# A change to a kernel

A Trainium2 kernel in raw Bass. Each change is traced through the code before it is run; then its result is given, and at the end why.

## The inputs

From the reference program:

~~~python
D_MODEL = 1024
BATCH = 1
SEQ = 1024
DEPTH = 2
CHUNK = 64
N_EVEN = (DEPTH + 1) // 2
N_ODD = DEPTH // 2
A_HEADS = 8
A_KV_HEADS = 2
A_HEAD_DIM = 64
A_WINDOW = 128
A_WIN_CHUNKS = A_WINDOW // CHUNK
ROPE_THETA = 10000.0
B_HEADS = 4
B_HEAD_DIM = 128
B_CONV = 4
NORM_EPS = 1e-6
C_WIDTH = D_MODEL
C_HEADS = 4
C_BLOCK = C_WIDTH // C_HEADS
C_CONV = 4
C_EXP = 8.0
N_GROUPS = 4
EXPERTS_PER_GROUP = 8
N_EXPERTS = N_GROUPS * EXPERTS_PER_GROUP
TOP_K_INNER = 2
D_EXPERT = 512
MOE_BLOCK = 128
DN_ALPHA = (2.0 * DEPTH) ** 0.25
DN_BETA = (8.0 * DEPTH) ** -0.25
LN_EPS = 1e-5
A_Q = A_HEADS * A_HEAD_DIM
A_KV = A_KV_HEADS * A_HEAD_DIM
B_W = B_HEADS * B_HEAD_DIM
HYB_IN = A_Q + 2 * A_KV + 4 * B_W + 2 * B_HEADS
HYB_MIX = A_Q + B_W
HYB_SPLITS = [A_Q, A_Q + A_KV, A_Q + 2 * A_KV, A_Q + 2 * A_KV + 3 * B_W,
              A_Q + 2 * A_KV + 4 * B_W, A_Q + 2 * A_KV + 4 * B_W + B_HEADS]
kernel_name = "hybrid_swa_deltanet_rglru_hmoe"
F32 = jnp.float32
~~~

The reference program's inputs, by name, type and shape:

~~~text
x: float32 [1, 1024, 1024]
positions: int32 [1, 1024]
hyb_w_in: float32 [1, 1024, 2824]
hyb_sinks: float32 [1, 8]
hyb_conv_w: float32 [1, 4, 1536]
hyb_a_log: float32 [1, 4]
hyb_dt_bias: float32 [1, 4]
hyb_norm_g: float32 [1, 128]
hyb_w_out: float32 [1, 1024, 1024]
rec_w_in: float32 [1, 1024, 2048]
rec_conv_w: float32 [1, 4, 1024]
rec_conv_b: float32 [1, 1024]
rec_w_a: float32 [1, 4, 256, 256]
rec_b_a: float32 [1, 1024]
rec_w_x: float32 [1, 4, 256, 256]
rec_b_x: float32 [1, 1024]
rec_lambda: float32 [1, 1024]
rec_w_out: float32 [1, 1024, 1024]
moe_rg_w: float32 [2, 1024, 4]
moe_rg_b: float32 [2, 4]
moe_re_w: float32 [2, 1024, 32]
moe_re_b: float32 [2, 32]
moe_w_gate: float32 [2, 32, 1024, 512]
moe_w_up: float32 [2, 32, 1024, 512]
moe_w_down: float32 [2, 32, 512, 1024]
ln_g: float32 [2, 2, 1024]
ln_b: float32 [2, 2, 1024]
~~~

## The kernel

This version passes the check below. Parts that the changes do not touch are left out, as marked.

~~~python
from contextlib import ExitStack
import numpy as np
import concourse.bass as bass
from concourse import mybir
from concourse.alu_op_type import AluOpType as ALU
ACT = mybir.ActivationFunctionType
F32 = mybir.dt.float32
F32R = mybir.dt.float32r
I32 = mybir.dt.int32
AX = mybir.AxisListType.X
P = 128
SEQ = 1024
D = 1024
NT = SEQ // P
KC = D // P
HALF = 512
# ... lines 17 to 25 left out
F = 512
# ... lines 27 to 31 left out
PIECE = 2048
RAW, EARLY, SPLIT = 6, 3, 4
# ... lines 34 to 71 left out
    def __init__(self, eng, sem, base=0):
        self.eng, self.sem, self.base, self.n = eng, sem, base, 0
# ... lines 74 to 77 left out
def program(nc, a, out):
    ctx = ExitStack()
    with ctx:
        def sb(name, shape, dt=F32, scope=ctx):
            return scope.enter_context(nc.sbuf_tensor(name, shape, dt))
        def sb_both(name, shape, scope=ctx):
            with ExitStack() as passing:
                plain = sb(name, shape, scope=passing)
            return plain, sb(name + "_r", shape, F32R, scope=scope)
        stage_sems = []
        def sem(name):
            stage_sems.append(nc.alloc_semaphore(name))
            return stage_sems[-1]
# ... lines 91 to 94 left out
        h_dram = nc.dram_tensor("h_rows", (SEQ, D), F32, kind="Internal").ap()
        y_dram = nc.dram_tensor("expert_rows", (2 * SEQ, D), F32, kind="Internal").ap()
        ps = ctx.enter_context(nc.psum_tensor("ps", [P, 8, HALF], F32))
        h, h_r = sb_both("h", [P, NT, D])
        hT, hT_r = sb_both("hT", [P, KC, SEQ])
        cst = sb("cst", [P, N_CONST])
        rows = sb("rows", [P, N_ROW])
        gates = sb("gates", [P, 2, NT])
        src_idx = sb("src_idx", [P, TABLE], I32)
        dst_idx = sb("dst_idx", [P, TABLE], I32)
        ctl = sb("ctl", [1, TABLE + 1], I32)
# ... lines 106 to 118 stand in the diff
                raw = sb(f"raw{layer}", [P, EARLY, PIECE], scope=experts)
                landed = [sem(f"landed{layer}{slot}") for slot in range(RAW)]
# ... lines 121 to 127 stand in the diff
        self.nc, self.a, self.sb, self.sem = nc, a, sb, sem
        self.sb_both, self.h_r, self.hT_r = sb_both, h_r, hT_r
        self.ps, self.h, self.hT, self.cst, self.rows = ps, h, hT, cst, rows
        self.gates, self.src_idx, self.dst_idx, self.ctl = gates, src_idx, dst_idx, ctl
# ... lines 132 to 145 left out
def hybrid(m):
    nc, a, sb, sem = m.nc, m.a, m.sb, m.sem
# ... lines 148 to 150 left out
    scope = ExitStack()
    with scope:
        z = sb("z", [P, NT, HALF], scope=scope)
        bkq = sb("bkq", [P, 2, B_HEADS, SEQ], scope=scope)
        vb, vb_r = m.sb_both("vb", [P, NT, B_HEADS, P], scope=scope)
# ... lines 156 to 164 left out
        inner = ExitStack()
        with inner:
            qT = sb("qT", [P, 4, SEQ], scope=inner)
            kT = sb("kT", [P, SEQ], scope=inner)
# ... lines 169 to 174 left out
def project(m, qT, kT, v_tok, z, bkq, vb, vb_r, beta, g_raw):
    nc, a, sb, sem, ps, hT = m.nc, m.a, m.sb, m.sem, m.ps, m.hT
    scope = ExitStack()
    with scope:
        w_vs, w_vs_r = m.sb_both("w_vs", [P, KC, P + 8], scope=scope)
        w_z = sb("w_z", [P, KC, HALF], scope=scope)
        w_ch, w_lo = m.sb_both("w_ch", [P, 2, KC, P], scope=scope)
        x_rest = sb("x_rest", [P, 2, SEQ], F32R, scope=scope)
        conv_w = sb("conv_w", [P, 12, CONV], scope=scope)
        x_hi = ([m.h_r[:, 3 + c, :] for c in range(5)] + [x_rest[:, c, :] for c in range(2)]
                + [w_vs_r[:].rearrange("p c f -> p (c f)")[:, 0:SEQ]])
# ... lines 186 to 191 left out
        raw = sb("raw", [P, 2, CONV - 1 + SEQ], scope=scope)
# ... lines 193 to 200 left out
        s_w = [sem(f"w_ch_in{j}") for j in range(2)]
        proj, evac, post, fin = sem("projected"), sem("evacuated"), sem("posted"), sem("finished")
        conv, silu = sem("convolved"), sem("activated")
# ... lines 204 to 206 left out
        PI = float(np.float32(3.1415925))
        with nc.Block() as block:
            @block.sync
            def _(sp):
                sp.dma_start(w_vs[:], a["w_vs"]).then_inc(s_wv, 16)
                for q in range(4):
                    cols = slice(2 * q * P, 2 * (q + 1) * P)
                    sp.dma_start(hT[:, :, cols], a["xT"][:, :, cols]).then_inc(s_x[q], 16)
# ... lines 215 to 219 left out
                for n in range(N_CH):
                    if n >= 2:
                        sp.wait_ge(proj, 2 * NT + n - 1)
                    sp.dma_start(w_ch[:, n % 2], a["w_ch"][n]).then_inc(s_w[n % 2], 16)
            @block.tensor
            def _(pe):
                pe.wait_ge(s_wv, 16)
                for g in range(2 * NT):
                    t = g % NT
                    w, n = (w_vs, P + 8) if g < NT else (w_z, HALF)
# ... lines 230 to 238 left out
                    mm.then_inc(proj, 1)
                def main(n):
                    pe.wait_ge(w_split, n + 1)
                    pe.wait_ge(evac, 2 * NT if n < 2 else 2 * NT + n - 1)
                    for c in range(KC):
                        if n == 0:
                            pe.wait_ge(x_split, c + 1)
                        for u in range(2):
                            cols = slice(u * HALF, (u + 1) * HALF)
                            mm = three(pe, ps[:, 2 * (n % 2) + u, :], (w_hi(n)[:, c, :], w_lo[:, n % 2, c, :]),
                                       (x_hi[c][:, cols], x_lo[:, c, cols]), c == 0, c == KC - 1)
                    mm.then_inc(proj, 1)
                def after(n):
# ... lines 252 to 260 left out
                    if n < 13:
                        lhs = m.c(C_PERM) if n < N_QK else m.c(C_ONES)
                        for u in range(2):
                            rhs = (raw[:, n % 2, CONV - 1 + u * HALF:CONV - 1 + (u + 1) * HALF] if n < N_QK
                                   else sq[:, n % 2, u * HALF:(u + 1) * HALF])
# ... lines 266 to 277 left out
            def _(act):
                steps = Steps(act, s_act)
                def take_w(n):
                    act.wait_ge(s_w[n % 2], 16 * (n // 2 + 1))
                    if n >= LATER:
                        act.wait_ge(fin, N_QK)
                    act.activation(w_hi(n), w_ch[:, n % 2], ACT.Copy).then_inc(w_taken, 1)
                for g in range(2 * NT):
                    t = g % NT
                    if g == NT:
                        for q in range(4):
                            act.wait_ge(s_x[q], 16)
                        for c in range(KC - 1):
                            act.activation(x_hi[c], hT[:, c, :], ACT.Copy).then_inc(x_taken, 1)
                        act.wait_ge(proj, NT)
                        act.activation(x_hi[KC - 1], hT[:, KC - 1, :], ACT.Copy).then_inc(x_taken, 1)
                        take_w(0)
                        take_w(1)
                    act.wait_ge(proj, g + 1)
                    if g < NT:
                        steps.link(act.activation(v_tok[:, t, :], ps[:, g % 4, 0:P], ACT.Copy))
                        act.activation(small[:, t, :], ps[:, g % 4, P:P + 8], ACT.Copy).then_inc(evac, 1)
# ... lines 300 to 316 left out
                for n in range(N_CH):
                    act.wait_ge(proj, 2 * NT + n + 1)
                    if n >= N_QK + 2:
                        act.wait_ge(conv, n - 1 - N_QK)
                    elif n >= 2:
                        act.wait_ge(fin, n - 1)
                    act.activation(raw[:, n % 2, CONV - 1:].rearrange("p (u f) -> p u f", u=2),
                                   ps[:, 2 * (n % 2):2 * (n % 2) + 2, :], ACT.Copy).then_inc(evac, 1)
# ... lines 325 to 328 left out
                    if n >= N_QK:
                        act.wait_ge(conv, n - N_QK + 1)
# ... lines 331 to 337 left out
            def _(v):
# ... lines 339 to 350 left out
                for k, dst in enumerate((sin, cos)):
# ... lines 352 to 359 left out
                    last = v.tensor_scalar(dst, dst, PI, -PI, ALU.min, ALU.max)
                    if k:
                        last.then_inc(ang, 1)
# ... lines 363 to 370 left out
                def split_w(n):
                    v.wait_ge(w_taken, n + 1)
                    take_low(v, w_lo[:, n % 2], w_ch[:, n % 2], w_hi(n)).then_inc(w_split, 1)
                split_w(0)
                split_w(1)
                v.wait_ge(proj, 2 * NT)
                for c in range(KC):
                    v.wait_ge(x_taken, c + 1)
                    take_low(v, x_lo[:, c, :], hT[:, c, :], x_hi[c]).then_inc(x_split, 1)
# ... lines 380 to 406 left out
                for n in range(N_CH):
                    if n >= N_QK:
# ... lines 409 to 418 left out
                        ins.then_inc(conv, 1)
# ... lines 420 to 424 left out
def attention(m, qT, kT, v_tok, z, inverse, joins):
    nc, sb, sem, ps, hT = m.nc, m.sb, m.sem, m.ps, m.hT
    scope = ExitStack()
    C = P // 2
    with scope:
# ... lines 430 to 436 left out
        s_dve, s_v, before = sem("att_dve"), sem("att_v_back"), sem("att_v_zero")
        raw = lambda t: ps[:, 2 * (t % 2):2 * (t % 2) + 2, :].rearrange("p b (h w) -> p (b h) w", w=P)
        with nc.Block() as block:
# ... lines 440 to 461 left out
            def _(pe):
                def scores(t):
                    if t >= 2:
                        pe.wait_ge(expd, t - 1)
                    for i in range(4):
                        for g in range(A_KV):
                            b = 64 * g
                            for half in range(2):
# ... lines 470 to 475 left out
                                else:
                                    first = t * P - C + C * half
# ... lines 478 to 538 left out
            def _(act):
# ... lines 540 to 551 left out
                def copy_p(t):
# ... lines 553 to 555 left out
                    act.activation(pT[:, t % 2].rearrange("p h w -> p (h w)"), ps[:, 4:6, :].rearrange("p b f -> p (b f)"),
                                   ACT.Copy).then_inc(p_out, 1)
                def copy_y(t):
                    act.wait_ge(mixed, t + 1)
                    act.activation(hT[:, 0:4, t * P:(t + 1) * P], ps[:, 6 + t % 2, :].rearrange("p (c w) -> p c w", w=P),
                                   ACT.Copy).then_inc(y_done, 1)
# ... lines 562 to 568 left out
SUB = 32
def delta_keys(m, bkq, kbg, kg, attnT, beta, g_raw, Gc, glast, at_dram, bt_dram, s_sys):
    nc, sb, sem, ps = m.nc, m.sb, m.sem, m.ps
    scope = ExitStack()
    H = B_HEADS
    with scope:
# ... lines 575 to 588 left out
        with nc.Block() as block:
# ... lines 590 to 622 left out
            def _(act):
                act.wait_ge(b_turned, 1)
                act.activation(bT[:], ps[0:NT * H, 7, 0:P], ACT.Copy).then_inc(bt_out, 1)
                act.wait_ge(gc_out, 1)
                act.activation(bg[:], Gc[:], ACT.Exp).then_inc(bg_exp, 1)
                for t in range(NT):
# ... lines 629 to 640 left out
                    act.activation(ends[:, j], g[:, :, P - 1], ACT.Copy).then_inc(gexp, 1)
# ... lines 642 to 682 left out
            def _(sp):
                sp.wait_ge(bt_out, 1)
                sp.dma_start(bt_dram, bT[:]).then_inc(s_sys, 16)
                for t in range(NT):
                    sp.wait_ge(at_out, t + 1)
                    for b in range(P // SUB):
                        rows = slice(SUB * b, SUB * (b + 1))
                        cols = slice(t * P + SUB * b, t * P + SUB * (b + 1))
                        sp.dma_start(at_dram[t, :, b].rearrange("h j i -> j h i"), bkq[rows, 0, :, cols]).then_inc(s_sys, 16)
class Inverse:
    def __init__(self, m, scope, at_dram, bt_dram, t_dram, s_sys, s_inv):
        sb, sem = m.sb, m.sem
# ... lines 695 to 716 left out
    def eliminate(self, v, steps, j):
        rows, cols = SUB - 1 - j, j + 1
# ... lines 719 to 763 left out
def delta_net(m, z, bkq, vb, kbg, kg, attnT, beta, glast, joins):
    nc, sb, sem, ps, hT = m.nc, m.sb, m.sem, m.ps, m.hT
    scope = ExitStack()
    H = B_HEADS
    PAIRS = NT // 2
    with scope:
# ... lines 770 to 792 left out
        with nc.Block() as block:
# ... lines 794 to 946 left out
            def _(act):
                act.wait_ge(zeroed, 1)
                def copy_uw(t):
# ... lines 950 to 953 left out
                    act.activation(wT[:, j], bank(XB(t)), ACT.Copy)
                    act.activation(u[:, j], bank(TB(t)), ACT.Copy).then_inc(uw_out, 1)
# ... lines 956 to 965 left out
                def copy_y(t):
                    act.wait_ge(y_turned, t + 1)
                    act.activation(hT[:, 4:8, span(t)], bank(YB), ACT.Copy).then_inc(y_done, 1)
                for p in range(PAIRS + 1):
                    join, use = stages(p)
                    for t in use:
                        rms(t)
                    for t in join:
# ... lines 974 to 993 stand in the diff
        s_dve, ax_mm, ax_out, decays, scanned = sem("r_dve"), sem("ax_mm"), sem("ax_out"), sem("r_decays"), sem("scanned")
# ... lines 995 to 1000 stand in the diff
        with nc.Block() as block:
            @block.gpsimd
            def _(pool):
                for c in range(KC):
                    pool.wait_ge(ax_out, 2 * c + 2)
                    pool.tensor_tensor(i[:, c % 2, :], i[:, c % 2, :], xr[:, c, :], ALU.mult).then_inc(driven, 1)
# ... lines 1007 to 1015 stand in the diff
                    if n == 3:
                        sp.dma_start(w_ax[:], a["w_ax"]).then_inc(s_ax, 16)
                    if n in (KC, KC + 1):
                        for t in range(0, 6) if n == KC else range(6, NT):
                            sp.wait_ge(row_ready, t + 1)
                            sp.dma_start(m.h_dram[t * P:(t + 1) * P, :], m.h[:, t, :]).then_inc(rows_stored[t // 6], 16)
            @block.tensor
            def _(pe):
                def project_chunk(n):
# ... lines 1025 to 1028 left out
                    for c in range(KC):
                        if n == 0:
                            pe.wait_ge(x_split, c + 1)
                        for hf in range(2):
                            cols = slice(hf * HALF, (hf + 1) * HALF)
                            mm = three(pe, ps[:, 2 * j + hf, :], (w_hi[:, j, c, :], w_lo[:, j, c, :]),
                                       (x_hi[:, c, cols], x_lo[:, c, cols]), c == 0, c == KC - 1)
# ... lines 1036 to 1062 stand in the diff
                take_w(1)
                act.wait_ge(lam_in, 1)
                act.activation(rate[:, 1, :], rate[:, 1, :], ACT.Exp, scale=-1.0).then_inc(lam_exp, 1)
                act.wait_ge(zero, 1)
                for n in range(KC):
                    act.wait_ge(proj, n + 1)
                    if n >= 2:
                        act.wait_ge(conv, n - 1)
# ... lines 1071 to 1076 stand in the diff
                    n, j = KC + c, c % 2
                    for x, dst in enumerate((r, i)):
                        act.wait_ge(ax_mm, 2 * c + x + 1)
                        if c >= 2:
                            act.wait_ge(scanned, c - 1)
                        act.activation(dst[:, j, :].rearrange("p (u f) -> p u f", u=2), ps[:, 4 + 2 * x:6 + 2 * x, :],
                                       ACT.Sigmoid, bias=vec[:, 5 + x, c:c + 1]).then_inc(ax_out, 1)
# ... lines 1084 to 1089 stand in the diff
                    if c == 5:
                        act.wait_ge(conv, KC)
                    act.activation(gate[:, c, :].rearrange("p (u f) -> p u f", u=2), ps[:, 2 * j:2 * j + 2, :],
                                   ACT.Gelu_apprx_tanh).then_inc(evac, 1)
                    if n + 2 < N:
                        take_w(n + 2)
            @block.vector
            def _(v):
                steps = Steps(v, s_dve)
                v.memset(raw[:, :, 0:CONV - 1], 0.0).then_inc(zero, 1)
# ... lines 1100 to 1105 stand in the diff
                    take_low(v, x_lo[:, c, :], hT[:, c, :], x_hi[:, c, :]).then_inc(x_split, 1)
                split_w(1)
                v.wait_ge(s_vec, 16)
                lam = vec[:, 7, :]
                steps.link(v.tensor_scalar(rate[:, 0, :], lam, -1.0, None, ALU.mult))
# ... lines 1111 to 1116 left out
                for n in range(KC):
                    v.wait_ge(evac, n + 1)
                    dst = xr[:, n, :]
                    steps.link(v.tensor_scalar(dst, raw[:, n % 2, 0:SEQ], vec[:, 0, n:n + 1], vec[:, 4, n:n + 1],
                                               ALU.mult, ALU.add))
                    for k in range(1, CONV):
                        ins = v.scalar_tensor_tensor(dst, raw[:, n % 2, k:k + SEQ], vec[:, k, n:n + 1], dst,
# ... lines 1124 to 1126 left out
                    ins.then_inc(conv, 1)
                    split_w(n + 2)
                    for t in ROWS.get(n, ()):
                        if t == 0:
                            v.wait_ge(s_ln, 16)
# ... lines 1132 to 1137 stand in the diff
                    v.tensor_tensor(gate[:, c, :], gate[:, c, :], den[:, c % 2, :], ALU.mult).then_inc(gated, 1)
                v.wait_ge(rows_stored[1], 16 * 2)
                for c in range(KC):
                    j = c % 2
                    s, hc = root[:, j, :], den[:, j, :]
                    v.wait_ge(decays, c + 1)
                    if c >= 2:
# ... lines 1145 to 1150 stand in the diff
                    v.wait_ge(rooted, c + 1)
                    steps.link(v.tensor_tensor(i[:, j, :], i[:, j, :], s, ALU.mult))
                    v.tensor_tensor_scan(hc, r[:, j, :], i[:, j, :], 0.0, ALU.mult, ALU.add).then_inc(scanned, 1)
                    if KC + c + 2 < N:
                        split_w(KC + c + 2)
                gate_chunk(KC - 1)
def idle(m, pe, bank, n):
    for _ in range(n):
        pe.matmul(m.ps[:, bank, :], m.c(C_ID), m.cst[:, 0:HALF], start=True, stop=True)
def three(pe, out, lhs, rhs, start, stop):
    pe.matmul(out, lhs[0], rhs[0], start=start, stop=False)
    pe.matmul(out, lhs[0], rhs[1], start=False, stop=False)
    return pe.matmul(out, lhs[1], rhs[0], start=False, stop=stop)
def take_low(v, low, whole, high):
    return v.tensor_tensor(low, whole, high.bitcast(F32), ALU.subtract)
class LayerNorm:
# ... lines 1167 to 1172 left out
    def statistics(self, v, steps, t):
        x, st = self.h[:, t, :], self.stats[:, t % 2]
        v.bn_stats(st[:, 0:6], x[:, 0:HALF])
        steps.link(v.bn_stats(st[:, 6:12], x[:, HALF:]))
# ... lines 1177 to 1196 left out
class Route:
    def __init__(self, m, layer, scope):
        sb = lambda x, shape: m.sb(f"{x}_rt{layer}", shape, scope=scope)
# ... lines 1200 to 1206 left out
def mix_and_route(m, layer, raw, landed, y, route):
    nc, a, sb, sem, ps, h, hT, cst = m.nc, m.a, m.sb, m.sem, m.ps, m.h, m.hT, m.cst
    scope = ExitStack()
    n_ = lambda x: f"{x}_o{layer}"
    with scope:
        w_out, w_lo = m.sb_both(n_("w_out"), [P, KC, D], scope=scope)
        w_hi = sb(n_("w_out_hi"), [P, KC, D], F32R, scope=scope)
        y_in, y_hi, y_lo, spent = y
        if y_hi is None:
            spent, y_hi = m.sb_both(n_("y_hi"), [P, KC, SEQ], scope=scope)
        ln = sb(n_("ln"), [P, 2, D], scope=scope)
# ... lines 1218 to 1227 left out
        s_w = [sem(n_(f"w_in{q}")) for q in range(4)]
        y_taken, y_split, w_taken, w_split = (sem(n_(x)) for x in ("y_taken", "y_split", "w_taken", "w_split"))
        proj, summed, varied, rooted, scaled = (sem(n_(x)) for x in ("proj", "summed", "varied", "rooted", "scaled"))
# ... lines 1231 to 1236 left out
        LOW, HIGH = slice(0, KC // 2), slice(KC // 2, KC)
        span = lambda t: slice(t * P, (t + 1) * P)
        LAST = NT - 1
# ... lines 1240 to 1243 left out
        BATCHES = [slice(0, 4), slice(4, 7), slice(7, 8)]
        LG, RK = slice(0, 4 * ROUTES), slice(4 * ROUTES, 4 * (ROUTES + EXPERTS))
# ... lines 1246 to 1248 left out
        with nc.Block() as block:
            @block.gpsimd
            def _(pool):
                pool.wait_ge(s_ln, 32)
                for t in range(NT):
                    pool.wait_ge(gained, t + 1)
                    pool.tensor_tensor(h[:, t, :], h[:, t, :], ln[:, 1, :], ALU.add).then_inc(ready, 1)
            @block.sync
            def _(sp):
                for q in range(4):
                    sp.dma_start(w_out[:, 2 * q:2 * q + 2, :], a["w_out"][layer][:, 2 * q:2 * q + 2, :]).then_inc(s_w[q], 16)
                sp.dma_start(ln[:], a["ln"][layer, 0].partition_broadcast(P)).then_inc(s_ln, 16)
                sp.dma_start(ln_col[:], a["ln_col"][layer]).then_inc(s_ln, 16)
                sp.dma_start(w_route[:], a["w_route"][layer]).then_inc(s_wr, 16)
                residual = a["x"] if layer == 0 else m.h_dram
                sp.dma_start(h[:], residual.rearrange("(t p) d -> p t d", p=P)).then_inc(s_h, 16)
                for k in range(EARLY):
                    load_piece(sp, m, layer, 0, k, raw[:, k, :], landed[k])
# ... lines 1267 to 1271 left out
            def _(pe):
                def project(t, hf, chunks):
                    cols = slice(hf * HALF, (hf + 1) * HALF)
                    for c in chunks:
                        if t == 0 and hf == 0:
                            pe.wait_ge(w_split, c + 1)
                        mm = three(pe, ps[:, 2 * (t % 2) + hf, :], (y_hi[:, c, span(t)], y_lo[:, c, span(t)]),
                                   (w_hi[:, c, cols], w_lo[:, c, cols]), c == 0, c == KC - 1)
                        if c == KC - 1:
                            mm.then_inc(proj, 1)
# ... lines 1282 to 1303 left out
                def rank(k):
                    pe.wait_ge(chosen, k + 1)
                    first = BATCHES[k].start
# ... lines 1307 to 1359 left out
            def _(v):
# ... lines 1361 to 1363 left out
                for kind, n in order:
                    if kind == "y":
                        v.wait_ge(y_taken, n + 1)
                        take_low(v, y_lo[:, :, span(n)], y_in[:, :, span(n)], y_hi[:, :, span(n)]).then_inc(y_split, 1)
                    else:
                        v.wait_ge(w_taken, n + 1)
                        take_low(v, w_lo[:, n, :], w_out[:, n, :], w_hi[:, n, :]).then_inc(w_split, 1)
                v.wait_ge(s_ln, 32)
                v.wait_ge(s_h, 16)
                def normalise(t):
                    st = stats[:, t % 2]
                    for hf in range(2):
# ... lines 1376 to 1379 left out
                        v.wait_ge(proj, 2 * t + hf + 1)
                        v.scalar_tensor_tensor(x, x, ALPHA, ps[:, 2 * (t % 2) + hf, :], ALU.mult, ALU.add).then_inc(summed, 1)
                        v.wait_ge(summed, 2 * t + hf + 1)
# ... lines 1383 to 1392 left out
                def gain(t):
# ... lines 1394 to 1396 left out
                    v.tensor_tensor(by_block(h[:, t, :]), xn[t], by_block(ln[:, 0, :]), ALU.mult).then_inc(gained, 1)
                def shift(t):
                    v.wait_ge(gained, t + 1)
                    v.tensor_tensor(h[:, t, :], h[:, t, :], ln[:, 1, :], ALU.add).then_inc(ready, 1)
# ... lines 1401 to 1482 left out
            def _(act):
                for kind, n in order:
                    if kind == "y":
                        act.activation(y_hi[:, :, span(n)], y_in[:, :, span(n)], ACT.Copy).then_inc(y_taken, 1)
                    else:
                        act.wait_ge(s_w[n // 2], 16)
                        act.activation(w_hi[:, n, :], w_out[:, n, :], ACT.Copy).then_inc(w_taken, 1)
# ... lines 1490 to 1511 left out
class Overflow:
    def __init__(self, m, layer, route, scope):
        sb = lambda x, shape: m.sb(f"{x}_ov{layer}", shape, scope=scope)
        sem = lambda x: m.sem(f"{x}_ov{layer}")
# ... lines 1516 to 1545 left out
    def assign(self, v):
# ... lines 1547 to 1560 left out
        first, hi, bl, used, rank = (self.k[:, n, :] for n in range(5))
# ... lines 1562 to 1600 left out
    def gate(self, v):
# ... lines 1602 to 1608 left out
def expert_blocks(m, layer, raw, landed, route):
    nc, a, sb, sem, ps, cst, hT = m.nc, m.a, m.sb, m.sem, m.ps, m.cst, m.hT
    scope = ExitStack()
    n_ = lambda x: f"{x}_e{layer}"
    with scope:
        more = sb(n_("raw_more"), [P, RAW - EARLY - 1, PIECE], scope=scope)
        w_hi = sb(n_("w_hi"), [P, SPLIT, PIECE], F32R, scope=scope)
        w_lo = sb(n_("w_lo"), [P, SPLIT, PIECE], F32R, scope=scope)
# ... lines 1617 to 1644 left out
        first = lambda q, j: start(q) and j == 0
# ... lines 1646 to 1657 left out
        with nc.Block() as block:
# ... lines 1659 to 1720 left out
            def _(pe):
# ... lines 1722 to 1726 left out
                def into_hidden(j, p, bank, c0):
                    pe.wait_ge(split, p.number() + 1)
                    for c in range(c0, c0 + 4):
                        cols = slice((c - c0) * F, (c - c0 + 1) * F)
                        mm = three(pe, ps[:, bank, :], (x_hi[:, j, c, :], x_lo[:, j, c, :]),
                                   (w_hi[:, p.split, cols], w_lo[:, p.split, cols]), c == 0, c == KC - 1)
                    mm.then_inc(used, 1)
                def out_of_hidden(p, c0):
                    pe.wait_ge(split, p.number() + 1)
                    for c in range(c0, c0 + 2):
                        for half in range(2):
                            at = (c - c0) * D + half * HALF
                            cols = slice(at, at + HALF)
                            mm = three(pe, ps[:, 6 + half, :], (hid_hi[:, c, :], hid_lo[:, c, :]),
                                       (w_hi[:, p.split, cols], w_lo[:, p.split, cols]), c == 0, c == FC - 1)
# ... lines 1742 to 1747 left out
                def body(q, j):
                    b = 2 * q + j
                    pe.wait_ge(x_split, b + 1)
                    if not first(q, j):
# ... lines 1752 to 1754 left out
                    if not first(q, j):
# ... lines 1756 to 1759 left out
                    if not first(q, j):
# ... lines 1761 to 1766 left out
                idle(m, pe, 7, 8)
# ... lines 1768 to 1777 left out
            def _(act):
                def take(p):
# ... lines 1780 to 1782 left out
                    act.activation(w_hi[:, p.split, :], ring[p.raw], ACT.Copy).then_inc(taken, 1)
                def take_x(b, j):
                    act.wait_ge(x_turned, b + 1)
                    act.activation(x_hi[:, j].rearrange("p c w -> p (c w)"), ps[:, 0:2, :].rearrange("p b f -> p (b f)"),
                                   ACT.Copy).then_inc(x_high, 1)
                def take_hidden(b):
                    act.wait_ge(h_turned, b + 1)
                    act.activation(hid_hi[:].rearrange("p c w -> p (c w)"), ps[:, 4, :], ACT.Copy).then_inc(h_high, 1)
                def copy_y(b, j, done):
                    act.wait_ge(used, done)
                    act.wait_ge(y_free, b + 1)
                    act.activation(y[:, j, :], ps[:, 6:8, :].rearrange("p b f -> p (b f)"), ACT.Copy).then_inc(y_out, 1)
                def body(q, j):
                    b = 2 * q + j
                    for k in range(EARLY if first(q, j) else 0, 4):
# ... lines 1798 to 1800 left out
                    if not first(q, j):
                        take(Piece(q, j, 4))
                        act.wait_ge(hid_out, b)
                    act.wait_ge(used, 2 if first(q, j) else 12 * q + 6 * j)
                    act.activation(act_g, ps[:, 2, :], ACT.Silu).then_inc(silu, 1)
                    if not first(q, j):
# ... lines 1807 to 1822 left out
            def _(v):
                def rest(p):
                    v.wait_ge(taken, p.number() + 1)
                    v.tensor_tensor(w_lo[:, p.split, :], ring[p.raw], w_hi[:, p.split, :].bitcast(F32), ALU.subtract
# ... lines 1827 to 1839 left out
                def body(q, j):
                    b = 2 * q + j
                    if not first(q, j):
                        rest(Piece(q, j, 0))
                        multiply(b - 1, 4 if start(q) else 12 * q + 6 * j - 4)
                    for k in range(EARLY - 1 if first(q, j) else 1, 4):
                        rest(Piece(q, j, k))
                    if not first(q, j):
# ... lines 1848 to 1851 left out
                def between(b):
                    if b == 0:
                        over.finish(v)
                    if b == 1:
                        over.gate(v)
                over.assign(v)
                for k in range(EARLY - 1):
                    rest(Piece(0, 0, k))
                rest_x(0, 0)
                r = every_block(v, body, between)
                multiply(2 * r + 1, 12 * r + 8)
# ... lines 1863 to 1869 stand in the diff
    last = out is not None
    with scope:
        y = sb(n_("y"), [P, NT, 2, D], scope=scope)
        diag = sb(n_("diag"), [P, NT, 2, P], scope=scope)
        ln = sb(n_("ln"), [P, 2, D], scope=scope) if last else None
        ln_col = None if last else sb(n_("ln_col"), [P, 2, KC], scope=scope)
# ... lines 1876 to 1881 stand in the diff
            ("gained", "ready", "last_ready", "turned", "ht_out", "high_out", "stored", "dve"))
        LAST = NT - 1
        span = lambda t: slice(t * P, (t + 1) * P)
        half = lambda hf: slice(hf * HALF, (hf + 1) * HALF)
        with nc.Block() as block:
            if last:
                @block.gpsimd
                def _(pool):
                    pool.wait_ge(s_ln, 16)
                    for t in range(LAST):
                        pool.wait_ge(gained, t + 1)
                        pool.tensor_tensor(h[:, t, :], h[:, t, :], ln[:, 1, :], ALU.add).then_inc(ready, 1)
            @block.sync
            def _(sp):
                rows = m.y_dram.rearrange("(k t p) d -> t k p d", k=2, p=P)
                for t in range(NT):
                    for k in range(2):
                        sp.dma_start(y[:, t, k, :], rows[t, k]).then_inc(s_y[t][k], 16)
                    if t == 0 and last:
# ... lines 1901 to 1907 stand in the diff
                    for hf in range(2):
                        sp.wait_ge(last_ready, hf + 1)
                        sp.dma_start(out[0][span(LAST), half(1 - hf)], h[:, LAST, half(1 - hf)]).then_inc(stored, 16)
                    sp.wait_ge(stored, 16 * (NT + 1))
            @block.tensor
            def _(pe):
                def mix(t):
                    pe.wait_ge(spread, t + 1)
                    for hf in range(2):
                        if t >= 2:
                            pe.wait_ge(summed, 2 * (t - 2) + hf + 1)
                        for k in range(2):
                            if hf == 0:
                                pe.wait_ge(s_y[t][k], 16)
                            mm = pe.matmul(ps[:, 2 * (t % 2) + hf, :], diag[:, t, k, :], y[:, t, k, half(hf)],
# ... lines 1923 to 1933 left out
                idle(m, pe, 7, 2)
                for t in range(NT):
                    mix(t)
                    if t >= 2 and not last:
                        turn(t - 2)
                if not last:
# ... lines 1940 to 1942 left out
            def _(v):
# ... lines 1944 to 1950 left out
                def gain(t, cols=slice(0, D)):
                    v.tensor_tensor(h[:, t, cols], h[:, t, cols], ln[:, 0, cols], ALU.mult).then_inc(gained, 1)
                def scale_last(st):
                    v.wait_ge(scaled, NT)
                    v.tensor_scalar(h[:, LAST, HALF:], h[:, LAST, HALF:], st[:, 15:16], st[:, 16:17], ALU.mult, ALU.add
                                    ).then_inc(high_normed, 1)
                for t in range(NT):
                    st = stats[:, t % 2]
                    for hf in range(2):
                        x = h[:, t, half(hf)]
                        v.wait_ge(mixed, 2 * t + hf + 1)
                        v.scalar_tensor_tensor(x, x, ALPHA, ps[:, 2 * (t % 2) + hf, :], ALU.mult, ALU.add).then_inc(summed, 1)
                        v.wait_ge(summed, 2 * t + hf + 1)
                        ins = v.bn_stats(st[:, 6 * hf:6 * hf + 6], x)
                    link(ins)
                    v.bn_aggr(st[:, 12:14], st[:, 0:12]).then_inc(varied, 1)
                    if t and last:
# ... lines 1968 to 1976 left out
                if last:
                    for n, cols in enumerate((half(1), half(0))):
                        if n:
                            v.wait_ge(normed, NT)
                        gain(LAST, cols)
                        v.wait_ge(gained, LAST + n + 1)
                        v.tensor_tensor(h[:, LAST, cols], h[:, LAST, cols], ln[:, 1, cols], ALU.add).then_inc(last_ready, 1)
# ... lines 1984 to 1991 left out
            def _(act):
# ... lines 1993 to 2000 left out
                for t in range(NT):
# ... lines 2002 to 2005 left out
                    cols = half(0) if t == LAST else slice(0, D)
                    act.activation(h[:, t, cols], h[:, t, cols], ACT.Identity, scale=st[:, 15:16], bias=st[:, 16:17]
                                   ).then_inc(normed, 1)
                    if t and not last:
                        evict(t - 1)
                if not last:
                    evict(LAST)
def lay_out(x, positions, hyb_w_in, hyb_sinks, hyb_conv_w, hyb_a_log, hyb_dt_bias, hyb_norm_g,
# ... lines 2014 to 2021 left out
    q = w[:, 0:512].reshape(D, 2, 4, A_HD).transpose(0, 2, 1, 3).reshape(D, 512)
    ch = np.concatenate([q, w[:, 512:640], w[:, 768:2304]], axis=1)
    cols = lambda v: v.reshape(KC, P).T
    rec = rec_w_in[0]
    out = {
# ... lines 2027 to 2032 left out
        "w_ch": tiles(ch),
# ... lines 2034 to 2036 left out
        "w_out": np.stack([hyb_w_out[0], rec_w_out[0]]).reshape(2, KC, P, D).transpose(0, 2, 1, 3),
        "rec_w_ch": tiles(np.concatenate([rec[:, D:], rec[:, :D]], axis=1)),
        "rec_vec": np.stack([cols(v) for v in (*rec_conv_w[0], rec_conv_b[0], rec_b_a[0], rec_b_x[0], rec_lambda[0])], axis=1),
        "w_ax": np.stack([rec_w_a[0], rec_w_x[0]]).reshape(2, 4, 2, P, 2 * P).transpose(3, 0, 1, 2, 4),
# ... lines 2041 to 2059 left out
~~~

## The check

Each version is built for the chip and then run in the instruction-level simulator with its race detector on. The run must end, and the outputs must be finite and agree with the reference within bounds. A version can fail by a data race, a semaphore race, a deadlock, NaN or inf, wrong values, a read of memory that it has not written, or a refusal by the build. The simulator fills memory that was never written with NaN and refuses most reads of bytes that still belong to an earlier tile.

## Change 1, to the kernel above

~~~diff
--- before.py
+++ after.py
@@ -106,13 +106,15 @@
         m = Machine(nc, a, sb, sb_both, sem, ps, h, h_r, hT, hT_r, cst, rows, gates, src_idx, dst_idx, ctl, h_dram, y_dram)
         hybrid(m)
         end_stage()
+        first = ExitStack()
         for layer in range(2):
             y = (hT, None, hT_r, None)
             if layer == 1:
                 place = (nc.sbuf_usable_end - 4 * KC * SEQ) // 64 * 64
                 gate = nc.alloc_sbuf_tensor_at("gelu", [P, KC, SEQ], F32, offset=place)
                 gate_r = nc.alloc_sbuf_tensor_at("gelu_r", [P, KC, SEQ], F32R, offset=place)
-                recurrent(m, gate)
+                with first:
+                    recurrent(m, gate, w_ch)
                 y = (gate, hT_r, gate_r, gate)
             experts = ExitStack()
             with experts:
@@ -121,7 +123,9 @@
                 route = Route(m, layer, experts)
                 mix_and_route(m, layer, raw, landed, y, route)
                 expert_blocks(m, layer, raw, landed, route)
-            combine(m, layer, out if layer == 1 else None)
+            if layer == 0:
+                w_ch = sb_both("rw_ch", [P, 2, KC, P], scope=first)
+            combine(m, layer, out if layer == 1 else None, w_ch[0])
             end_stage()
 class Machine:
     def __init__(self, nc, a, sb, sb_both, sem, ps, h, h_r, hT, hT_r, cst, rows, gates, src_idx, dst_idx, ctl, h_dram, y_dram):
@@ -974,20 +978,22 @@
                         copy_uw(t)
                     for t in use:
                         copy_y(t)
-def recurrent(m, gate):
+def recurrent(m, gate, w_first):
     nc, a, sb, sem, ps, hT = m.nc, m.a, m.sb, m.sem, m.ps, m.hT
     scope = ExitStack()
     with scope:
-        w_ch, w_lo = m.sb_both("rw_ch", [P, 2, KC, P], scope=scope)
+        w_ch, w_lo = w_first
         w_hi = sb("rw_hi", [P, 2, KC, P], F32R, scope=scope)
         x_hi = sb("rx_hi", [P, KC, SEQ], F32R, scope=scope)
         x_lo = m.hT_r
         r, i, root, den = (m.h[:, 2 * k:2 * k + 2, :] for k in range(4))
-        w_ax = sb("w_ax", [P, 2, 4, 2, 2 * P], scope=scope)
+        w_ax, ax_lo = m.sb_both("w_ax", [P, 2, 4, 2, 2 * P], scope=scope)
         vec = sb("rec_vec", [P, 8, KC], scope=scope)
         rate = sb("rate", [P, 6, KC], scope=scope)
         xr = sb("xr", [P, KC, SEQ], scope=scope)
-        ln = sb("rec_ln", [P, 2, D], scope=scope)
+        ln, ln_r = m.sb_both("rec_ln", [P, 2, D], scope=scope)
+        ax_hi = ln_r[:].rearrange("p s (x k w) -> p s x k w", x=2, k=2)
+        xr_hi, xr_lo = (sb(f"xr_{x}", [P, 2, SEQ], F32R, scope=scope) for x in ("hi", "lo"))
         raw = gate[:, 5:KC, :].rearrange("p c s -> p (c s)")[:, 0:2 * (CONV - 1 + SEQ)].rearrange("p (j s) -> p j s", j=2)
         s_vec, s_ax, s_w = sem("vec_in"), sem("ax_in"), [sem(f"rw_in{j}") for j in range(2)]
         proj, evac, conv, zero = sem("r_proj"), sem("r_evac"), sem("r_conv"), sem("r_zero")
@@ -995,6 +1001,7 @@
         x_taken, x_split, w_taken, w_split = (sem(x) for x in ("rx_taken", "rx_split", "rw_taken", "rw_split"))
         lam_in, lam_exp, rate_out, rooted, prepared = (sem(x) for x in ("lam_in", "lam_exp", "rate_out", "rooted", "prepared"))
         driven, gated, tanhed = sem("r_driven"), sem("r_gated"), sem("r_tanhed")
+        ax_taken, ax_split = sem("r_ax_taken"), sem("r_ax_split")
         s_ln, row_ready, rows_stored = sem("rec_ln_in"), sem("row_ready"), [sem(f"rows_stored{k}") for k in range(2)]
         N = 2 * KC
         ROWS = {1: (0,), 2: (1,), 3: (2, 3), 4: (4,), 5: (5, 6), 6: (7,)}
@@ -1007,9 +1014,8 @@
             @block.sync
             def _(sp):
                 sp.dma_start(vec[:], a["rec_vec"]).then_inc(s_vec, 16)
-                for n in range(N):
-                    if n >= 2:
-                        sp.wait_ge(proj, n - 1)
+                for n in range(2, N):
+                    sp.wait_ge(proj, n - 1)
                     sp.dma_start(w_ch[:, n % 2], a["rec_w_ch"][n]).then_inc(s_w[n % 2], 16)
                     if n == 2:
                         sp.dma_start(ln[:], a["ln"][0, 1].partition_broadcast(P)).then_inc(s_ln, 16)
@@ -1036,27 +1042,39 @@
                     mm.then_inc(proj, 1)
                 def gates_of(c):
                     hd, q = c // 2, c % 2
-                    pe.wait_ge(conv, 2 * hd + 2)
+                    pe.wait_ge(ax_split, 3 * hd + 3)
+                    out = slice(q * P, (q + 1) * P)
                     for x in range(2):
                         if c:
                             pe.wait_ge(ax_out, 2 * c + x - 1)
-                        for hf in range(2):
-                            for kt in range(2):
-                                mm = pe.matmul(ps[:, 4 + 2 * x + hf, :], w_ax[:, x, hd, kt, q * P:(q + 1) * P],
-                                               xr[:, 2 * hd + kt, hf * HALF:(hf + 1) * HALF], start=(kt == 0), stop=(kt == 1))
+                        for kt in range(2):
+                            for hf in range(2):
+                                cols = slice(hf * HALF, (hf + 1) * HALF)
+                                mm = three(pe, ps[:, 4 + 2 * x + hf, :], (ax_hi[:, hd % 2, x, kt, out], ax_lo[:, x, hd, kt, out]),
+                                           (xr_hi[:, kt, cols], xr_lo[:, kt, cols]), kt == 0, kt == 1)
                         mm.then_inc(ax_mm, 1)
-                idle(m, pe, 7, 5)
+                idle(m, pe, 7, 2)
                 for n in range(KC):
                     project_chunk(n)
-                pe.wait_ge(s_ax, 16)
                 for c in range(KC):
                     gates_of(c)
                     project_chunk(KC + c)
             @block.scalar
             def _(act):
                 def take_w(n):
-                    act.wait_ge(s_w[n % 2], 16 * (n // 2 + 1))
+                    if n >= 2:
+                        act.wait_ge(s_w[n % 2], 16 * (n // 2))
                     act.activation(w_hi[:, n % 2], w_ch[:, n % 2], ACT.Copy).then_inc(w_taken, 1)
+                def take_branch(hd):
+                    act.wait_ge(conv, 2 * hd + 2)
+                    if hd:
+                        act.wait_ge(ax_mm, 4 * hd)
+                    for kt in range(2):
+                        act.activation(xr_hi[:, kt, :], xr[:, 2 * hd + kt, :], ACT.Copy).then_inc(ax_taken, 1)
+                    if hd == 0:
+                        act.wait_ge(s_ax, 16)
+                        act.wait_ge(row_ready, NT)
+                    act.activation(ax_hi[:, hd % 2], w_ax[:, :, hd], ACT.Copy).then_inc(ax_taken, 1)
                 take_w(0)
                 for c in range(KC):
                     act.activation(x_hi[:, c, :], hT[:, c, :], ACT.Copy).then_inc(x_taken, 1)
@@ -1071,6 +1089,8 @@
                     act.activation(raw[:, n % 2, CONV - 1:].rearrange("p (u f) -> p u f", u=2),
                                    ps[:, 2 * (n % 2):2 * (n % 2) + 2, :], ACT.Copy).then_inc(evac, 1)
                     take_w(n + 2)
+                    if n == 6:
+                        take_branch(0)
                 act.wait_ge(rate_out, 1)
                 act.wait_ge(rows_stored[0], 16 * 6)
                 for c in range(KC):
@@ -1084,6 +1104,8 @@
                     act.wait_ge(ax_out, 2 * c + 2)
                     act.activation(root[:, j, :], r[:, j, :], ACT.Tanh, scale=rate[:, 0, c:c + 1]).then_inc(tanhed, 1)
                     act.activation(r[:, j, :], r[:, j, :], ACT.Exp, scale=rate[:, 5, c:c + 1]).then_inc(decays, 1)
+                    if c % 2 and c < KC - 1:
+                        take_branch(c // 2 + 1)
                     act.wait_ge(prepared, c + 1)
                     act.activation(root[:, j, :], root[:, j, :], ACT.Sqrt).then_inc(rooted, 1)
                     act.wait_ge(proj, n + 1)
@@ -1100,6 +1122,14 @@
                 def split_w(n):
                     v.wait_ge(w_taken, n + 1)
                     take_low(v, w_lo[:, n % 2], w_ch[:, n % 2], w_hi[:, n % 2]).then_inc(w_split, 1)
+                def split_branch(hd):
+                    if hd:
+                        v.wait_ge(ax_mm, 4 * hd)
+                    for kt in range(2):
+                        v.wait_ge(ax_taken, 3 * hd + kt + 1)
+                        take_low(v, xr_lo[:, kt, :], xr[:, 2 * hd + kt, :], xr_hi[:, kt, :]).then_inc(ax_split, 1)
+                    v.wait_ge(ax_taken, 3 * hd + 3)
+                    take_low(v, ax_lo[:, :, hd], w_ax[:, :, hd], ax_hi[:, hd % 2]).then_inc(ax_split, 1)
                 split_w(0)
                 for c in range(KC):
                     v.wait_ge(x_taken, c + 1)
@@ -1132,6 +1162,8 @@
                         row = m.h[:, t, :]
                         steps.link(v.tensor_tensor(row, row, ln[:, 0, :], ALU.mult))
                         v.tensor_tensor(row, row, ln[:, 1, :], ALU.add).then_inc(row_ready, 1)
+                    if n == 6:
+                        split_branch(0)
                 def gate_chunk(c):
                     v.wait_ge(evac, KC + c + 1)
                     v.wait_ge(scanned, c + 1)
@@ -1145,6 +1177,8 @@
                         v.wait_ge(gated, c - 1)
                     steps.link(v.tensor_tensor(hc, r[:, j, :], r[:, j, :], ALU.mult))
                     v.scalar_tensor_tensor(s, hc, 1.0, s, ALU.add, ALU.mult).then_inc(prepared, 1)
+                    if c % 2 and c < KC - 1:
+                        split_branch(c // 2 + 1)
                     if c:
                         gate_chunk(c - 1)
                     v.wait_ge(driven, c + 1)
@@ -1863,7 +1897,7 @@
                 rest(Piece(r, 2, 0))
                 rest_hidden(2 * r + 1)
                 rest(Piece(r, 2, 1))
-def combine(m, layer, out):
+def combine(m, layer, out, w_next):
     nc, a, sb, sem, ps, h, hT = m.nc, m.a, m.sb, m.sem, m.ps, m.h, m.hT
     scope = ExitStack()
     n_ = lambda x: f"{x}_c{layer}"
@@ -1876,6 +1910,7 @@
         stats = sb(n_("stats"), [P, 2, 17], scope=scope)
         eps = sb(n_("eps"), [P, 1], scope=scope)
         s_y = [[sem(n_(f"y{k}_in{t}")) for k in range(2)] for t in range(NT)]
+        s_next = sem(n_("next_w_in"))
         s_ln, spread, mixed, summed, varied, rooted, scaled, normed, high_normed = (sem(n_(x)) for x in
             ("ln_in", "spread", "mixed", "summed", "varied", "rooted", "scaled", "normed", "high_normed"))
         gained, ready, last_ready, turned, copied, high_out, stored, s_dve = (sem(n_(x)) for x in
@@ -1901,7 +1936,11 @@
                         sp.dma_start(ln[:], a["ln"][layer, 1].partition_broadcast(P)).then_inc(s_ln, 16)
                     if t == 1 and not last:
                         sp.dma_start(ln_col[:], a["ln_mid"]).then_inc(s_ln, 16)
-                if last:
+                if not last:
+                    for n in range(2):
+                        sp.dma_start(w_next[:, n], a["rec_w_ch"][n]).then_inc(s_next, 16)
+                    sp.wait_ge(s_next, 32)
+                else:
                     for t in range(LAST):
                         sp.wait_ge(ready, t + 1)
                         sp.dma_start(out[0][span(t), :], h[:, t, :]).then_inc(stored, 16)
~~~

### Trace

1. Hunks in order.
 - `program`: an outer stack `first`; `recurrent(m, gate, w_ch)` runs under it; `rw_ch` is allocated before layer 0's `combine`.
 - `recurrent` head: `w_ch, w_lo` come from outside; `ax_lo` shares the bytes of `w_ax`; `ax_hi` is a view of `ln_r`; `xr_hi` and `xr_lo` are new, [P,2,1024] each; semaphores `ax_taken` and `ax_split` are new.
 - SP: the loop starts at n=2.
 - PE: the gate products become `three`, banks 4 to 7; `idle` 5→2; the `s_ax` wait goes.
 - ACT: `take_w` count altered; `take_branch` at n==6 and at c=1,3,5.
 - DVE: `split_branch` at the same places.
 - `combine`: SP loads chunks 0 and 1 into `w_next` under `s_next`.

2. Prefetch. In layer 0 SP issues two DMAs, each +16 on `s_next`, then `sp.wait_ge(s_next, 32)`. The total of both is 32, so no partial count passes. The load lies inside `combine`'s Block and `end_stage()` follows; its body is left out. `rw_ch` is held by `first`, beneath `combine`'s own scope, so no `combine` tile shares it. Layer 1 passes the old handle, but the DMA sits under `not last`; no write occurs.

3. Does `take_w` count correctly? Chunk 2 is the first DMA on `s_w[0]`, giving 16; `16 * (2 // 2)` = 16. Chunk 3 on `s_w[1]`: 16. Chunk 15 is the seventh on slot 1: 112 = 16*7. Slot reuse is held by `sp.wait_ge(proj, n - 1)`: chunk 2 waits for proj 1, when chunk 0's matmuls, the last readers of `w_lo`, are complete. ACT's and DVE's reads precede those matmuls through `w_split`. The counts close.

4. Do `ax_hi` and `ln` collide? `ln` has 2048 words; the view is s=2, x=2, k=2, w=256, the same 2048. ACT writes it after `act.wait_ge(row_ready, NT)`. `ROWS` lists 1+1+2+1+2+1 = 8 rows, each incrementing `row_ready` on its last read of `ln`. Row 7 falls at n=6, before `split_branch(0)` in DVE order. At 8, every `ln` read is over.

5. Can n=6 deadlock? ACT: evac 7, `take_w(8)`, then `take_branch(0)`: conv 2, s_ax 16, row_ready 8. DVE at n=6 needs evac 7 and w_taken 9, both issued by ACT earlier, and then yields row_ready 8. SP's `w_ax` load is at n=3, needing only proj 2. DVE's `split_branch(0)` waits ax_taken 1, 2, 3. No cycle.

6. The removed `pe.wait_ge(s_ax, 16)`: PE waits `ax_split` 3, whose third increment follows ax_taken 3, which follows ACT's `s_ax` wait. The removed `conv` wait is carried by ACT's `conv, 2 * hd + 2`; hd=3 needs 8, available before the c loop's hd=3 call.

7. Reuse of `xr_hi` and `xr_lo`. `take_branch(1)` at c=1 waits ax_mm 4. `gates_of(0)` and `gates_of(1)` give 2 each, hence exactly 4. hd=2: 8; hd=3 at c=5: 12. DVE carries the same wait before `xr_lo`. `ax_hi` slot 0 is rewritten at hd=2, long after its products.

8. Cycle at c=1: ACT needs ax_mm 4. PE's `gates_of(1)` needs ax_out 1 and 2, both from c=0, and lies after chunk 8. ACT emits decays 2 before `take_branch(1)`; DVE needs only that (and older counts) before prepared 2, then splits with ACT's three increments. ACT waits for `prepared` after emitting them. Then `gate_chunk(0)` needs evac 9 and scanned 1, both from the c=0 trip. For hd=3, ax_split reaches 12 = 3*3+3. All turns are in order.

9. In-place low part: ACT reads `w_ax[:, :, hd]` before ax_taken 3hd+3; DVE then reads and writes the same addresses element for element. Shapes are [P,2,2,256] on all operands. Other heads' bytes are distinct. Both SBUF inputs start at partition 0, so the two-quadrant hazard of "VectorE: DVE Perf Modes" in the Trainium skill does not arise. Pool's `i * xr` only reads `xr`, which nothing overwrites.

10. PE groups. For each x: kt 0 on banks 4+2x and 5+2x with start, then kt 1 with stop. Each bank has its own group, and `first_mm` clears only its own bank according to "PSUM — Partial Sum Buffer", so interleaving hf is harmless. Chunk products use banks 0 to 3. The single increment on the last matmul covers all, since matmuls complete in order. Idle's bank 7 write precedes the group's start on the same queue. Bank reuse is guarded by `ax_out, 2 * c + x - 1`: c=1, x=0 needs 1, the read of banks 4 and 5.

11. Values: `xr = hi + lo`, weight = hi + lo, three products; indices `hd`, x, kt, `out` agree with the old layout. The result is finite and at least as precise.

12. Space. Outside: h 32 KiB, hT 32. In `recurrent`: rw_ch 8, rw_hi 8, rx_hi 32, w_ax 16, xr 32, ln 8, xr_hi 8, xr_lo 8 = 120, plus about 0.4 for vec and rate. `gate` takes 32 at the top. Sum 216.4 KiB, plus `cst` (at least 2), `rows` and indices. "SBUF — State Buffer" gives 224 KiB active and about 208 after a 16 KiB descriptor scratch. At 208 the last tiles would lie under `gate` chunks 0 to 2, and Gelu's write would meet PE's reads of `xr_lo`.

13. That limit is not a constant here: the code takes `nc.sbuf_usable_end`, and its value, any scratch setting, `N_CONST` and `N_ROW` are not printed. The total therefore cannot be completed; it fits only if the scratch is smaller than the usual one. Folding `ax_hi` into `ln_r` saves 8 KiB, which is what a limit near 224 KiB would require. The doubt stays open.

14. Weighing: no ordering, count, shape or bank fault was found. The riskiest new access is ACT's write of `ax_hi` over `ln`, closed by `act.wait_ge(row_ready, NT)`. The remaining risk is the room beneath `gate`; if it is lacking, a race on `xr_lo` or a refusal follows. The forecast is a pass, with moderate confidence.

Verdict before the run: it passes the check (chance of passing: 60 in 100).

### Result

The version failed with a data race.

~~~text
RaceCondition: Single-core race (core 0)
WRITE(gelu_7076) without proper synchronization with prior op READ(xr_hi) which is PE instruction #5591, but this WRITE is only synchronized with PE instructions through #5585.
Prior Instruction I-7638 :  PE Matmult out=[dt.float32@ps_set+2560:[[4096, 128], [1, 512]]] in=[dt.float32r@xr_hi_set+512:[[2048, 128], [1, 512]], dt.float32r@w_ax_r_set+128:[[4096, 128], [1, 128]]] start_tensor_calc=False stop_tensor_calc=False tile_size=(128, 128) tile_position=(0, 0) 
Current Instruction I-8241 : ACT Activation wait:S[r_proj]>=9 out=[dt.float32@gelu_7076_set:[[8192, 128], [1, 1024]]] in=[dt.float32@ps_set:[[4096, 128], [1, 1024]], 0, 1, 0] func=ActivationFunctionType.Gelu_apprx_tanh  update:S[r_evac]++1
~~~

## Trying a fix

Step 12 found this: the new tiles reach under `gate`. Gelu of chunk 0 (ACT, `r_proj` at least 9, ordered through PE #5585) overwrites `xr_hi`, which PE #5591 in `gates_of(1)` still reads. A repair must house the branch parts in bytes that are dead then.

~~~diff
--- before.py
+++ after.py
@@ -115,5 +115,5 @@
                 gate_r = nc.alloc_sbuf_tensor_at("gelu_r", [P, KC, SEQ], F32R, offset=place)
                 with first:
-                    recurrent(m, gate, w_ch)
+                    recurrent(m, gate, gate_r, w_ch)
                 y = (gate, hT_r, gate_r, gate)
             experts = ExitStack()
@@ -979,5 +979,5 @@
                     for t in use:
                         copy_y(t)
-def recurrent(m, gate, w_first):
+def recurrent(m, gate, gate_r, w_first):
     nc, a, sb, sem, ps, hT = m.nc, m.a, m.sb, m.sem, m.ps, m.hT
     scope = ExitStack()
@@ -991,8 +991,9 @@
         vec = sb("rec_vec", [P, 8, KC], scope=scope)
         rate = sb("rate", [P, 6, KC], scope=scope)
-        xr = sb("xr", [P, KC, SEQ], scope=scope)
+        xr, xr_r = m.sb_both("xr", [P, KC, SEQ], scope=scope)
         ln, ln_r = m.sb_both("rec_ln", [P, 2, D], scope=scope)
-        ax_hi = ln_r[:].rearrange("p s (x k w) -> p s x k w", x=2, k=2)
-        xr_hi, xr_lo = (sb(f"xr_{x}", [P, 2, SEQ], F32R, scope=scope) for x in ("hi", "lo"))
+        ax_hi = [part.rearrange("p (x k w) -> p x k w", x=2, k=2) for part in (ln_r[:, 0, :], gate_r[:, KC - 1, :])]
+        xr_hi = [gate_r[:, 1:3, :], gate_r[:, 3:5, :], xr_r[:, 0:2, :], xr_r[:, 0:2, :]]
+        xr_lo = [gate_r[:, 3:5, :], gate_r[:, 5:7, :], xr_r[:, 2:4, :], xr_r[:, 2:4, :]]
         raw = gate[:, 5:KC, :].rearrange("p c s -> p (c s)")[:, 0:2 * (CONV - 1 + SEQ)].rearrange("p (j s) -> p j s", j=2)
         s_vec, s_ax, s_w = sem("vec_in"), sem("ax_in"), [sem(f"rw_in{j}") for j in range(2)]
@@ -1051,6 +1052,6 @@
                             for hf in range(2):
                                 cols = slice(hf * HALF, (hf + 1) * HALF)
-                                mm = three(pe, ps[:, 4 + 2 * x + hf, :], (ax_hi[:, hd % 2, x, kt, out], ax_lo[:, x, hd, kt, out]),
-                                           (xr_hi[:, kt, cols], xr_lo[:, kt, cols]), kt == 0, kt == 1)
+                                mm = three(pe, ps[:, 4 + 2 * x + hf, :], (ax_hi[hd % 2][:, x, kt, out], ax_lo[:, x, hd, kt, out]),
+                                           (xr_hi[hd][:, kt, cols], xr_lo[hd][:, kt, cols]), kt == 0, kt == 1)
                         mm.then_inc(ax_mm, 1)
                 idle(m, pe, 7, 2)
@@ -1070,10 +1071,12 @@
                     if hd:
                         act.wait_ge(ax_mm, 4 * hd)
+                    if hd == 2:
+                        act.wait_ge(driven, 4)
                     for kt in range(2):
-                        act.activation(xr_hi[:, kt, :], xr[:, 2 * hd + kt, :], ACT.Copy).then_inc(ax_taken, 1)
+                        act.activation(xr_hi[hd][:, kt, :], xr[:, 2 * hd + kt, :], ACT.Copy).then_inc(ax_taken, 1)
                     if hd == 0:
                         act.wait_ge(s_ax, 16)
                         act.wait_ge(row_ready, NT)
-                    act.activation(ax_hi[:, hd % 2], w_ax[:, :, hd], ACT.Copy).then_inc(ax_taken, 1)
+                    act.activation(ax_hi[hd % 2], w_ax[:, :, hd], ACT.Copy).then_inc(ax_taken, 1)
                 take_w(0)
                 for c in range(KC):
@@ -1128,7 +1131,7 @@
                     for kt in range(2):
                         v.wait_ge(ax_taken, 3 * hd + kt + 1)
-                        take_low(v, xr_lo[:, kt, :], xr[:, 2 * hd + kt, :], xr_hi[:, kt, :]).then_inc(ax_split, 1)
+                        take_low(v, xr_lo[hd][:, kt, :], xr[:, 2 * hd + kt, :], xr_hi[hd][:, kt, :]).then_inc(ax_split, 1)
                     v.wait_ge(ax_taken, 3 * hd + 3)
-                    take_low(v, ax_lo[:, :, hd], w_ax[:, :, hd], ax_hi[:, hd % 2]).then_inc(ax_split, 1)
+                    take_low(v, ax_lo[:, :, hd], w_ax[:, :, hd], ax_hi[hd % 2]).then_inc(ax_split, 1)
                 split_w(0)
                 for c in range(KC):
~~~

Heads 0 and 1 use `gate` chunks whose Gelu follows their products through `proj`; heads 2 and 3 use `xr` chunks 0 to 3, dead once `driven` is 4. Odd weights move to chunk 7, in case `ln` reaches chunk 0. Pool reaches that count from sigmoids issued earlier, so no cycle arises. The aliases over `raw` and `xr`, and any larger overlap of the lower tiles, remain as risks, though a pass is likelier. Chance of passing: 82 in 100.

The patched version passed the check.

The run confirms that the branch parts and the odd weights have safe homes in the simulator; the patched version was not run on a chip. It cures the fault and keeps the three-product gates and the prefetch. ACT waits for `driven` 4 before it rewrites `xr` chunks 0 and 1. Its own writes need only 2, but the 4 is not spare: DVE then writes `xr_lo` over chunks 2 and 3, and only its wait for `ax_taken` carries ACT's `driven` 4 to it. That `ln` might reach chunk 0 rests on unprinted sizes, and no run tested the move to chunk 7 alone.

## Why change 1 failed

`gate` stands at a fixed offset from `nc.sbuf_usable_end`, outside the scoped stack, so only size or order keeps tiles off it. Before the change the stack was 16 KiB shorter. Waiting alone would not help, and a chip would be harmed: `take_branch(1)` overwrites part of Gelu chunk 0 before `gate_chunk(0)` reads it, and the code orders it so. The bytes themselves must be dead.

The trace in hindsight. Step 12 summed 216.4 KiB against "about 208". Step 13 then set it aside: "its value, any scratch setting, `N_CONST` and `N_ROW` are not printed". It kept a smaller scratch open because folding `ax_hi` into `ln_r` saves 8 KiB, which is no evidence about the limit. The unprinted tiles could only raise a total that already exceeded 208. Step 14 forecast a pass on that hope, and wrongly called ACT's write of `ax_hi` over `ln` the riskiest new access: the wait for `row_ready` orders that one, while nothing orders Gelu of chunk 0 after the reads of `xr_hi` in `gates_of(1)`.

Step 12 also named only `xr_lo` as the tile that Gelu's write would meet. `xr_hi` is met first, because it is allocated first and reaches chunk 0. The message shows that `gate` begins within or below the first 4 KiB of `xr_hi`. So `xr_lo`, which starts 8 KiB into the pair, lies above chunk 0, and the pair's 16 KiB reach at least into chunk 3, past the "chunks 0 to 2" of step 12.

Step 11's claim that the result is at least as precise fails: the bytes are shared, so Gelu chunk 0 is damaged even with every wait met. Steps 7 and 8 counted semaphores correctly, but never set the new tiles against the writes to `gate`. The patched version drops the 16 KiB, leaving the printed sum near 200.4 KiB.

To carry over. When a change adds scoped SBUF tiles beside a tensor placed at a fixed offset from the end, add the tiles up against the usable size (about 208 KiB per partition on trn2), and treat an excess as an alias: a write to the shared bytes must be ordered after the last use of what they hold, reads included. Missing sizes that can only enlarge a sum already over the limit are no reason to leave it open.
